# A change to a kernel

A Trainium2 kernel in raw Bass. Each change is traced through the code before it is run; then its result is given, and at the end why.

## The inputs

From the reference program:

~~~python
D_MODEL = 1024
BATCH = 1
SEQ = 512
DEPTH = 2
ATTN_HEADS = 8
HEAD_DIM = 64
ATTN_WIDTH = ATTN_HEADS * HEAD_DIM
DILATED_PATTERNS = ((128, 1), (512, 4), (2048, 16))
REL_BUCKETS = 32
REL_MAX_DISTANCE = 1024
SSD_HEADS = 16
SSD_HEADDIM = 64
SSD_INNER = SSD_HEADS * SSD_HEADDIM
SSD_GROUPS = 2
SSD_STATE = 128
SSD_XBC = SSD_INNER + 2 * SSD_GROUPS * SSD_STATE
SSD_CONV = 7
SSD_CHUNK = 128
SC_WIDTH = 512
SC_CONV = 3
MIX_WIDTH = ATTN_WIDTH + SSD_INNER + SC_WIDTH
N_IN = 3 * ATTN_WIDTH + SSD_INNER + SSD_XBC + 2 * SSD_HEADS + 3 * SC_WIDTH
D_FF = 2816
FFN_CONV = 3
EPS = 1e-6
NEG_INF = -1e30
kernel_name = "hybrid_dilated_ssd_shortconv_encoder"
_drawn_inputs = setup_inputs
def setup_inputs(seed: int = 0) -> dict:
    key = jax.random.key(seed)
    ks = jax.random.split(key, 24)
    nrm = lambda k, shape: jax.random.normal(k, shape, jnp.float32)
    dt0 = jnp.exp(jax.random.uniform(ks[8], (DEPTH, 2, SSD_HEADS), jnp.float32,
                                     math.log(1e-3), math.log(1e-1)))
    return {
        "x": nrm(ks[0], (BATCH, SEQ, D_MODEL)),
        "rel_table": 0.5 * nrm(ks[1], (REL_BUCKETS, ATTN_HEADS)),
        "norm1_g": 1.0 + 0.1 * nrm(ks[2], (DEPTH, D_MODEL)),
        "w_in": nrm(ks[3], (DEPTH, D_MODEL, N_IN)) * D_MODEL ** -0.5,
        "q_norm_g": 1.0 + 0.1 * nrm(ks[4], (DEPTH, HEAD_DIM)),
        "k_norm_g": 1.0 + 0.1 * nrm(ks[5], (DEPTH, HEAD_DIM)),
        "ssd_conv_w": nrm(ks[6], (DEPTH, SSD_CONV, SSD_XBC)) * SSD_CONV ** -0.5,
        "ssd_conv_b": 0.01 * nrm(ks[7], (DEPTH, SSD_XBC)),
        "ssd_dt_bias": dt0 + jnp.log(-jnp.expm1(-dt0)),
        "ssd_a_log": jnp.log(jax.random.uniform(ks[9], (DEPTH, 2, SSD_HEADS), jnp.float32, 1.0, 16.0)),
        "ssd_d": 1.0 + 0.1 * nrm(ks[10], (DEPTH, SSD_HEADS)),
        "ssd_norm_g": 1.0 + 0.1 * nrm(ks[11], (DEPTH, SSD_INNER)),
        "sc_conv_w": nrm(ks[12], (DEPTH, SC_CONV, SC_WIDTH)) * SC_CONV ** -0.5,
        "sc_conv_b": 0.01 * nrm(ks[13], (DEPTH, SC_WIDTH)),
        "w_out": nrm(ks[14], (DEPTH, MIX_WIDTH, D_MODEL)) * MIX_WIDTH ** -0.5,
        "norm2_g": 1.0 + 0.1 * nrm(ks[15], (DEPTH, D_MODEL)),
        "ffn_w_up": nrm(ks[16], (DEPTH, D_MODEL, 2 * D_FF)) * D_MODEL ** -0.5,
        "ffn_conv_w": nrm(ks[17], (DEPTH, FFN_CONV, 2 * D_FF)) * FFN_CONV ** -0.5,
        "ffn_conv_b": 0.01 * nrm(ks[18], (DEPTH, 2 * D_FF)),
        "ffn_w_down": nrm(ks[19], (DEPTH, D_FF, D_MODEL)) * D_FF ** -0.5,
    }
def setup_inputs(seed=0):
    import zlib
    import numpy as np
    out = dict(_drawn_inputs(seed))
    spreads = {}
    factors = {'q_norm_g': 6.744,
     'k_norm_g': 5.996,
     'ssd_conv_b': 3.958,
     'sc_conv_b': 8.0,
     'ffn_conv_b': 6.478}
    for name, (base, spread) in spreads.items():
        noise = np.random.default_rng([zlib.crc32(name.encode()), seed]).standard_normal(out[name].shape)
        drawn = base * np.exp(spread * noise) if base else spread * noise
        out[name] = __import__('jax').numpy.asarray(drawn.astype(out[name].dtype))
    for name, factor in factors.items():
        out[name] = (out[name] * factor).astype(out[name].dtype)
    return out
~~~

## The kernel

This version passes the check below. Parts that the changes do not touch are left out, as marked.

~~~python
import math
from contextlib import ExitStack
import numpy as np
import concourse.bass as bass
from concourse import mybir
F32, F32R = mybir.dt.float32, mybir.dt.float32r
ACT, ALU = mybir.ActivationFunctionType, mybir.AluOpType
P = 128
D_MODEL, SEQ, DEPTH = 1024, 512, 2
HEADS, HEAD_DIM = 8, 64
PATTERNS = ((128, 1), (512, 4), (2048, 16))
BUCKETS, MAX_DISTANCE = 32, 1024
SSD_HEADS, SSD_GROUPS = 16, 2
SSD_TAPS, D_FF = 7, 2816
EPS, NEG = 1e-6, -1e30
ATTN_W, SSD_W, SC_W = 512, 1024, 512
KT = D_MODEL // P
QT = SEQ // P
CHUNK = KT * P
FF_T = D_FF // P
DOWN_C = -(-FF_T // KT)
DIR = 32
REL = 2 * SEQ
TOEP = 2 * SEQ - P
COPIES = P // 8 + 7
C_XBC, C_QK, C_V, C_Z, C_SC = 0, 12, 20, 24, 32
C_DT = 44
_at = 0
def _cols(n):
    global _at
    _at += n
    return _at - n
PA_N1, PA_N2, PA_QG, PA_KG = _cols(KT), _cols(KT), _cols(1), _cols(1)
PA_CONV7, PA_D, PA_SNG = _cols(12 * 8), _cols(8), _cols(8)
PA_SC, PA_FF = _cols(4 * 4), _cols(2 * FF_T * 4)
PA_DTB, PA_ALOG = _cols(64), _cols(64)
PA_N = _at
CONSTS = ("ident", "ones", "le", "ge", "gt", "lt", "headones")
OUT_ORDER = [(m, j) for j in range(2) for m in range(6)] + [(m, j) for m in (6, 7) for j in range(2)]
XBC_ORDER = (8, 9, 10, 11, 0, 1, 2, 3, 4, 5, 6, 7)
CHUNKS = ([("qk", n) for n in range(8)] + [("dt", 0)] + [("v", j) for j in range(4)] + [("xbc", n) for n in XBC_ORDER]
          + [("sc", j) for j in range(12)] + [("z", t) for t in range(8)] + [("o1", m) for m in range(8)]
          + [("o2", m) for m in range(8)] + [("up", j) for j in range(2 * FF_T)] + [("dn", i) for i in range(DOWN_C * KT)])
NCH = len(CHUNKS)
POS = {c: i for i, c in enumerate(CHUNKS)}
SLOTS = CHUNKS[POS["sc", 0]:POS["o2", 0]]
TILES = ([("qk", n) for n in range(8)] + [("dt", 0)] + [("xbc", n) for n in XBC_ORDER] + [("sc", j) for j in range(12)]
         + [("z", t) for t in range(8)] + [("o1", m) for m in range(8)] + [("o2", h) for h in range(16)] + [("up", j) for j in range(2 * FF_T)] + [("down", m) for m in range(KT)])
def _tile_banks():
    place, used, last = {}, {0: 0, 1: 0, 7: 0}, 1
    for kind, i in TILES:
        if kind in ("xbc", "o2", "up"):
            last = (1, 7, 0)[{"xbc": XBC_ORDER.index(i) if kind == "xbc" else 0, "o2": i, "up": i + 1}[kind] % 3]
        elif kind == "down":
            last = (1, 0, 1, 0, 1, 0, 7, 1)[i]
        else:
            last = 1 - last % 7
        place[kind, i] = last, used[last]
        used[last] += 1
    return place, used
TILE_BANK, BANK_USES = _tile_banks()
XBC_BANK7 = sum(TILE_BANK["xbc", n][0] == 7 for n in XBC_ORDER)
UNITS = 4 * HEADS
PAIRS = UNITS // 2
BLOCKS_BEFORE = [11 * (p + 1) // 2 for p in range(PAIRS)]
LAST_PAIR = {n: min(p for p in range(PAIRS) if BLOCKS_BEFORE[p] >= KT * n) for n in range(1, 12)}
R_ROW = SSD_HEADS
def head_of(u):
    return 2 * (u // 8) + u % 2, u % 8 // 2
GROUP_AT = (2, 13)
SEG_AT = {GROUP_AT[h // 8] + h % 8 + (1 if h % 8 < 3 else 2): h for h in range(SSD_HEADS)}
WEIGH_AT = {GROUP_AT[h // 8] + 2 + h % 8: h for h in range(SSD_HEADS)}
PAIR_AT = {GROUP_AT[t // 4] + 4 + 2 * (t % 4): t for t in range(SSD_HEADS // 2)}
NORMS = ("norm1", "ssd0", "ssd1", "norm2")
class Count:
    def __init__(self, handle, per, now):
        self.handle, self.per, self.now = handle, per, now
    def at(self, k):
        return self.handle, self.now[0] * self.per + k
class Steps:
    def __init__(self, eng, sem):
        self.eng, self.sem, self.n = eng, sem, 0
    def __call__(self, ins):
        ins.then_inc(self.sem, 1)
        self.n += 1
        self.eng.wait_ge(self.sem, self.n)
def build_trunk(nc, a):
    ctx = ExitStack()
    now = [0]
    def sb(name, shape, dt=F32):
        return ctx.enter_context(nc.sbuf_tensor(f"sb_{name}", shape, dt))
    def region(name, kb, *parts):
        found = {}
        for n, at, shape, dt in parts:
            assert at * 1024 + 4 * math.prod(shape[1:]) <= kb * 1024, n
            with ExitStack() as st:
                if at:
                    st.enter_context(nc.sbuf_tensor(f"pad_{n}", [P, int(at * 256)], F32))
                found[n] = st.enter_context(nc.sbuf_tensor(f"sb_{n}", shape, dt))
        sb(name, [P, int(kb * 256)])
        return found
    def sem(name, per=0):
        return Count(ctx.enter_context(nc.semaphore(name)), per, now)
    X = sb("x_stream", [P, KT, SEQ])
    CON = sb("constants", [P, len(CONSTS), P])
    con = {n: CON[:, i, :] for i, n in enumerate(CONSTS)}
    PAR = sb("params", [P, DEPTH, PA_N])
    EPSC = sb("eps_columns", [P, 2])
    W = sb("w_raw", [P, 2, CHUNK])
    WHI = sb("w_hi", [P, 2, CHUNK], F32R)
    WLO = sb("w_lo", [P, 2, CHUNK], F32R)
    T = sb("t_normed", [P, 2, SEQ])
    SQ = sb("squares", [P, 2, SEQ])
    RS = sb("rstd", [P, 2, SEQ])
    RSTD, RSTD2 = RS[:, 0, :], RS[:, 1, :]
    RCOL = sb("rstd_columns", [P, QT])
    DT = sb("dt", [P, QT, 64])
    DA = sb("dt_a", [P, 2, QT, DIR])
    SM = sb("small", [P, 4, QT * 64])
    EW = sb("decays", [P, QT, P])
    WS = sb("state_weights", [P, QT, 64])
    AS = SM[:, 0, :].rearrange("p (c n) -> p c n", n=64)
    NEGMAX = sb("neg_max", [P, 4])
    DEN = sb("softmax_sums", [P, 4])
    RDEN = sb("softmax_recips", [P, 4])
# ... lines 126 to 129 left out
    HHI, HLO, SQS = rh["h_hi"], rh["h_lo"], rh["sq_ssd"]
# ... lines 131 to 150 left out
    Q, K, XC, BC, V, QKSQ = (rm[n] for n in ("q_raw", "k_raw", "xc", "bc", "v", "qk_sq"))
    PTS, S, PR, BIAS = (rm[n] for n in ("probs_t", "scores", "probs", "bias_t"))
    QHI, QLO, KHI, KLO = (rm[n] for n in ("q_high", "q_low", "k_high", "k_low"))
    XT, SIN, BT, ER, EA, E = (rm[n] for n in ("x_tok", "s_in", "b_tok", "exp_rows", "exp_cs", "e"))
    HEAD_E = (E[:, 0, :, :], E[:, 1, :, :], rm["e_third"][:, :, :], SQ[:, :, :])
    SCC, CX, SCA, SCP, Z = (rm[n] for n in ("sc_c", "sc_cx", "sc_acc", "sc_prod", "z"))
    FHI, FLO, FG, FV, FS, FP = (rm[n] for n in ("ff_hi", "ff_lo", "ff_gate", "ff_val", "ff_silu", "ff_prod"))
    def mixed(part, k):
        if k < 8:
            return rm[f"m{part}_{('at', 'sc')[k // 4]}"][:, k % 4, :]
        return (rh[f"m{part}_ssd0"] if k < 12 else rm[f"m{part}_ssd1"])[:, k % 4, :]
    def conv_tile(n):
        return XC[:, n, :] if n < 8 else BC[:, n - 8, :]
    BANK = ctx.enter_context(nc.psum_tensor("banks", [P, 8, SEQ], F32))
    def bank(i):
        return BANK[:, i, :]
    CB = BANK[:, 2:4, :]
    scratch = nc.dram_tensor("bias_rows", [HEADS, COPIES, REL], F32).ap()
    sum_rows = nc.dram_tensor("sum_rows", [2, 2 * DIR, SEQ], F32).ap()
# ... lines 170 to 175 left out
    rows_landed = [sem(f"rows_landed{i}", 64) for i in range(4)]
# ... lines 177 to 197 left out
    at_tr, at_ptc = sem("at_tr", UNITS), sem("at_ptc", UNITS)
    at_pv, at_hi, at_lo = sem("at_pv", UNITS), sem("at_hi", 4), sem("at_lo", 4)
    dt_tr, dt_x, dt_e, dt_w, dt_ln, a_exp, dt_done, lndt_done, da_done = (
        sem(n, 1) for n in ("dt_tr", "dt_x", "dt_e", "dt_w", "dt_ln", "a_exp", "dt_done", "lndt_done", "da_done"))
    cs_mm, cs_row, cs_exp, cs_tr, cs_col, dec_mm, dec_exp, ws_done = (
        sem(n, 1) for n in ("cs_mm", "cs_row", "cs_exp", "cs_tr", "cs_col", "dec_mm", "dec_exp", "ws_done"))
    tok_tr, tok_copied = sem("tok_tr", 10), sem("tok_copied", 10)
    sin_first = sem("sin_first", 4)
    cb_mm, cb_done, xs_done, st_mm, sin_done = sem("cb_mm", 2), sem("cb_done", 4), sem("xs_done", 12), sem("st_mm", 12), sem("sin_done", 8)
    seg_done, e_done, g_done, y_mm = (
        sem(n, SSD_HEADS) for n in ("seg_done", "e_done", "g_done", "y_mm"))
    gs_done = sem("gs_done", SSD_HEADS // 2)
    yo_mm, y_read, t_read, z_copied, y_comb = (sem(n, 8) for n in ("yo_mm", "y_read", "t_read", "z_copied", "y_comb"))
    z_done = sem("z_done", 2)
    ff_tap, ff_silu, ff_hi, ff_lo = sem("ff_tap", 2 * FF_T), sem("ff_silu_done", FF_T), sem("ff_hi_done", FF_T), sem("ff_lo_done", FF_T)
    def dt_raw(n):
        return W[:, n % 2, 0:KT * 64].rearrange("p (k c) -> p k c", c=64)
    def dt_parts(n, part):
        return WHI[:, n % 2, :].rearrange("p (k c) -> p k c", c=P)[:, :, 64 * part:64 * part + 64]
    def head_e(h):
        return HEAD_E[h % 4]
    def par(col, n=1):
        return PAR[:, now[0], col:col + n]
    def x_sum(m, half):
        b, n = TILE_BANK["o2", 2 * m + half]
        return evac[b].at(n + 1)
    def column(d, h):
        return d * DIR + h
    def direction_chunk(j):
        d, i = j % 2, j // 2
        return d, (i if d == 0 else QT - 1 - i)
    block = ctx.enter_context(nc.Block())
    @block.sync
    def _(sp):
        x_rows = a["x_t"].rearrange("(k p) s -> p k s", p=P)
        par_rows = a["params"].rearrange("l p n -> p l n")
        def load_x(i):
            sp.dma_start(X[:, 2 * i:2 * i + 2, :], x_rows[:, 2 * i:2 * i + 2, :]).then_inc(x_landed[i].handle, 16)
        sp.dma_start(PAR[:, :, 0:PA_CONV7], par_rows[:, :, 0:PA_CONV7]).then_inc(gains_landed.handle, 16)
        load_x(0)
        def bias(h):
            rows = bass.AP(scratch.tensor, h * COPIES * REL + P - 1, [[REL - 8, P // 8], [REL - 1, 8], [1, TOEP]])
            sp.dma_start(BIAS[:, h % 4, :], rows)\
                .then_inc(bias_landed[h % 4].handle, 16)
        def load(pos, src, row, n=CHUNK):
            g = now[0] * NCH + pos
            if g >= 2:
                sp.wait_ge(w_lo.handle, g - 1)
            sp.dma_start(W[:, g % 2, 0:n], src[row, :, 0:n]).then_inc(w_landed[g % 2].handle, 16)
        def store_rows():
            def rows(which, c):
                return bass.AP(sum_rows.tensor, which * 2 * DIR * SEQ + P * c, [[SEQ, DIR], [DIR * SEQ, 2], [1, P]])
            sp.wait_ge(*cs_row.at(1))
            for c in range(QT):
                sp.dma_start(rows(0, c), T[DIR * c:DIR * c + DIR, 0, 0:2 * P].rearrange("p (d l) -> p d l", l=P))\
                    .then_inc(rows_stored.handle, 16)
            sp.wait_ge(*cs_exp.at(1))
            for c in range(QT):
                sp.dma_start(rows(1, c), ER[DIR * c:DIR * c + DIR, 0:2 * P].rearrange("p (d l) -> p d l", l=P))\
                    .then_inc(rows_stored.handle, 16)
        def head_rows(h):
            grp, n = h // 8, h % 8
            if h == 0:
                sp.wait_ge(*rows_stored.at(16 * 2 * QT))
                sp.wait_ge(*at_pv.at(UNITS))
            if n % 4 == 3:
                sp.wait_ge(*st_mm.at(6 * grp + 6))
            if h >= 4:
                sp.wait_ge(*y_mm.at(2 * ((h - 4) // 2) + 2))
            rows = bass.AP(sum_rows.tensor, h * SEQ, [[0, P], [DIR * SEQ, 2], [1, SEQ]])
            sp.dma_start(head_e(h), rows).then_inc(rows_landed[h % 4].handle, 16)
        def pair_exps(t):
            if t >= 2:
                sp.wait_ge(*y_read.at(t - 1))
            for d in range(2):
                rows = bass.AP(sum_rows.tensor, (2 * DIR + DIR * d + 2 * t) * SEQ + (P, 0)[d], [[SEQ, 2], [0, 64], [1, SEQ - P]])
                sp.dma_start(EA[:, t % 2, d, :], rows).then_inc(ea_landed[t % 2].handle, 16)
# ... lines 275 to 326 left out
    def _(pool):
        g = nc.gpsimd
        def w_low(n):
            pool.wait_ge(w_hi.handle, n + 1)
            if n % NCH == POS["dt", 0]:
                g.tensor_tensor(dt_parts(n, 1), dt_raw(n), dt_parts(n, 0).bitcast(F32), ALU.subtract).then_inc(w_lo.handle, 1)
                return
            g.tensor_tensor(WLO[:, n % 2, :], W[:, n % 2, :], WHI[:, n % 2, :].bitcast(F32), ALU.subtract).then_inc(w_lo.handle, 1)
        def low_after(kind, i):
            n = now[0] * NCH + POS[kind, i] + 2
            if (kind, i) == ("o2", 0):
                pool.wait_ge(w_lo.handle, n)
            if n < DEPTH * NCH:
                w_low(n)
        def sum_squares(grp):
            pool.wait_ge(*y_sq.at(4 * grp + 4))
            g.tensor_tensor(SQS[:, 0:2, :], SQS[:, 0:2, :], SQS[:, 2:4, :], ALU.add).then_inc(y_tree.handle, 1)
            pool.wait_ge(*y_tree.at(2 * grp + 1))
            g.tensor_tensor(SQS[:, 0, :], SQS[:, 0, :], SQS[:, 1, :], ALU.add).then_inc(y_tree.handle, 1)
        def scale_states(n):
            grp, j = n // 6, n % 6
            d, c = direction_chunk(j)
            col = column(d, 8 * grp)
            pool.wait_ge(*ws_done.at(1))
            pool.wait_ge(*tok_copied.at(5 * grp + 5))
            if j >= 2:
                pool.wait_ge(*st_mm.at(n - 1))
            g.tensor_tensor(SQ[:, j % 2, :].rearrange("p (h e) -> p h e", e=64), XT[:, c, :].rearrange("p (h e) -> p h e", e=64),
                            WS[:, c, col:col + 8].unsqueeze(2).to_broadcast([P, 8, 64]), ALU.mult).then_inc(xs_done.handle, 1)
        def add_directions(h):
            pool.wait_ge(*g_done.at(h + 1))
            g.tensor_tensor(head_e(h)[:, 0, :], head_e(h)[:, 0, :], head_e(h)[:, 1, :], ALU.add).then_inc(gs_done.handle, 1)
        def add_backward(t):
            pool.wait_ge(*y_read.at(t + 1))
            g.tensor_tensor(XC[:, t, 0:SEQ - P], XC[:, t, 0:SEQ - P], T[:, 1, 0:SEQ - P], ALU.add).then_inc(t_read.handle, 1)
        def gate(t):
            pool.wait_ge(*t_read.at(t + 1))
            pool.wait_ge(*z_done.at(t // 4 + 1))
            g.tensor_tensor(XC[:, t, :], XC[:, t, :], Z[:, t % 4, :], ALU.mult).then_inc(y_comb.handle, 1)
        w_low(0)
        w_low(1)
        for layer in range(DEPTH):
            now[0] = layer
            for pos in range(POS["sc", 0]):
                low_after(*CHUNKS[pos])
                if layer == 0 and CHUNKS[pos] == ("qk", 2):
                    pool.wait_ge(bias_row.handle, 2)
                    g.dma_start(scratch[:, :, :], rm["bias_row"][:, :].unsqueeze(1).to_broadcast([HEADS, COPIES, REL]))\
                        .then_inc(bias_stored.handle, 16)
            for s, (kind, i) in enumerate(SLOTS):
                if kind == "sc" and i % 3 == 2:
                    t = i // 3
                    pool.wait_ge(*sc_hi.at(t + 1))
                    g.tensor_tensor(rm["ml_sc"][:, t, :], SCP[:, :], rm["mh_sc"][:, t, :].bitcast(F32), ALU.subtract)\
                        .then_inc(sc_lo.handle, 1)
                for grp in range(SSD_GROUPS):
                    if 0 <= s - GROUP_AT[grp] < 3:
                        for j in range(2):
                            scale_states(6 * grp + 2 * (s - GROUP_AT[grp]) + j)
                if s in WEIGH_AT and WEIGH_AT[s] % 2 == 0:
                    add_directions(WEIGH_AT[s])
                if s in PAIR_AT:
                    add_backward(PAIR_AT[s])
                if s in (16, 17):
                    gate(2 * (s - 16))
                    gate(2 * (s - 16) + 1)
                if s in (20, 21, 22):
                    gate(s - 16)
                if s == 24:
                    gate(7)
# ... lines 397 to 400 left out
            for j in range(2 * FF_T):
                low_after("up", j)
                if j % 2 == 1:
                    t = j // 2
                    pool.wait_ge(*ff_hi.at(t + 1))
                    g.tensor_tensor(FLO[:, t, :], FP[:, :], FHI[:, t, :].bitcast(F32), ALU.subtract).then_inc(ff_lo.handle, 1)
            for i in range(DOWN_C * KT):
                low_after("dn", i)
    @block.scalar
    def _(act):
        sc = nc.scalar
        def w_high(n):
            act.wait_ge(w_landed[n % 2].handle, 16 * (n // 2 + 1))
            if n % NCH == POS["dt", 0]:
                sc.activation(dt_parts(n, 0), dt_raw(n), ACT.Copy).then_inc(w_hi.handle, 1)
                return
            sc.activation(WHI[:, n % 2, :], W[:, n % 2, :], ACT.Copy).then_inc(w_hi.handle, 1)
        def high_after(kind, i):
            act.wait_ge(*w_used.at(POS[kind, i] + 1))
            n = now[0] * NCH + POS[kind, i] + 2
            if n < DEPTH * NCH:
                w_high(n)
        def norm_high(norm, k):
            sc.activation(HHI[:, k, :], X[:, k, :], ACT.Copy, scale=par((PA_N1, PA_N2)[norm] + k)).then_inc(n_hi.handle, 1)
        def norm_square(norm, k):
            if k >= 3:
                act.wait_ge(*sq_added.at(7 * norm + k - 2))
            sc.activation(bank(4 + k % 2) if k else SQ[:, 0, :], X[:, k, :], ACT.Square).then_inc(sq_done.handle, 1)
        def first_square(k):
            sc.activation(QKSQ[:, k, :], X[:, k, :], ACT.Square).then_inc(sq_done.handle, 1)
        def root(name, src, mean_scale):
            n = NORMS.index(name)
            act.wait_ge(*ss_done.at(n + 1))
            dst = (RSTD, RSTD2, rm["rstd_ssd1"][:, :], RSTD)[n]
            sc.activation(dst, src, ACT.Ln, bias=EPSC[:, 0:1], scale=mean_scale).then_inc(ln_done.handle, 1)
            act.wait_ge(*ln_done.at(n + 1))
            sc.activation(dst, dst, ACT.Exp, scale=-0.5).then_inc(root_done.handle, 1)
        def scan_square(t):
            act.wait_ge(*y_comb.at(t + 1))
            if t >= 4:
                act.wait_ge(*ss_done.at(NORMS.index("ssd0") + 1))
            sc.activation(SQS[:, t % 4, :], XC[:, t, :], ACT.Square).then_inc(y_sq.handle, 1)
        def scan_high(t):
            act.wait_ge(*y_comb.at(t + 1))
            sc.activation(mixed("h", 8 + t), XC[:, t, :], ACT.Copy, scale=par(PA_SNG + t)).then_inc(y_hi.handle, 1)
        def qk_root_of(n):
            act.wait_ge(*qk_ss.at(n + 1))
            sc.activation(QKSQ[:, n, :], bank(6 + n % 2), ACT.Ln, bias=EPSC[:, 1 - n // 4:2 - n // 4],
                          scale=1.0 if n < 4 else 1.0 / HEAD_DIM).then_inc(qk_ln.handle, 1)
            act.wait_ge(*qk_ln.at(n + 1))
            sc.activation(QKSQ[:, n, :], QKSQ[:, n, :], ACT.Exp, scale=-0.5).then_inc(qk_root.handle, 1)
        def split_high(n):
            act.wait_ge(*qk_norm.at(n + 1))
            sc.activation((QHI, KHI)[n // 4][:, n % 4, :], (Q, K)[n // 4][:, n % 4, :], ACT.Copy).then_inc(qk_high.handle, 1)
        def centre_tap(i):
            n = XBC_ORDER[i]
            b, _ = TILE_BANK["xbc", n]
            col = PA_CONV7 + 8 * n
            act.wait_ge(*xbc_scaled.at(i + 1))
            sc.activation(conv_tile(n), bank(b), ACT.Identity, bias=par(col + 7), scale=par(col + 3)).then_inc(tap_first.handle, 1)
        def at_soft(u):
            act.wait_ge(*at_neg.at(u + 1))
            if u >= 4:
                act.wait_ge(*at_tr.at(u - 3))
            sc.activation(PR[:, u % 4, :], S[:, u % 2, :], ACT.Exp, bias=NEGMAX[:, u % 4:u % 4 + 1], scale=-1.0,
                          accum_out=DEN[:, u % 4:u % 4 + 1]).then_inc(at_exp.handle, 1)
        def at_evac(u):
            act.wait_ge(*at_tr.at(u + 1))
            if u >= 4:
                act.wait_ge(*at_pv.at(u - u % 2 - 2))
            sc.activation(PTS[:, u % 4, :, :], bank(4 + u % 2).rearrange("p (j i) -> p j i", i=P), ACT.Copy).then_inc(at_ptc.handle, 1)
        def head_exp(h):
            act.wait_ge(*seg_done.at(h + 1))
            sc.activation(head_e(h), head_e(h), ACT.Exp).then_inc(e_done.handle, 1)
        def gate_silu(last):
            for i in (last - 1, last):
                b, n = TILE_BANK["z", i]
                act.wait_ge(*evac[b].at(n + 1))
            sc.activation(Z[:, :, :], Z[:, :, :], ACT.Silu).then_inc(z_done.handle, 1)
            sc.preload_act_table_set("natural_log_exp_and_others")
        def at_out(t):
            act.wait_ge(*at_pv.at(8 * t + 8))
            sc.activation(rm["mh_at"][:, t, :], bank(6), ACT.Copy).then_inc(at_hi.handle, 1)
        act.wait_ge(eps_done.handle, 2)
        for layer in range(DEPTH):
# ... lines 486 to 516 left out
            act.wait_ge(par_landed.handle, 16)
            sc.activation(SM[:, 1, :], SM[:, 1, :], ACT.Exp).then_inc(dt_e.handle, 1)
            sc.activation(par(PA_ALOG, 64), par(PA_ALOG, 64), ACT.Exp).then_inc(a_exp.handle, 1)
            sc.activation(RCOL[:, :], bank(6).rearrange("p (c n) -> p c n", n=P)[:, :, R_ROW], ACT.Copy).then_inc(r_col.handle, 1)
            act.wait_ge(*dt_w.at(1))
            sc.activation(SM[:, 3, :], SM[:, 2, :], ACT.Ln).then_inc(dt_ln.handle, 1)
            high_after("v", 2)
            act.wait_ge(*dt_done.at(1))
            sc.activation(SM[:, 2, :], SM[:, 2, :], ACT.Ln).then_inc(lndt_done.handle, 1)
            high_after("v", 3)
            act.wait_ge(*r_col.at(1))
# ... lines 528 to 656 left out
    def _(dve):
        v = nc.vector
        step = Steps(dve, dve_step.handle)
        v.memset(EPSC[:, 0:1], EPS).then_inc(eps_done.handle, 1)
        v.memset(EPSC[:, 1:2], EPS * HEAD_DIM).then_inc(eps_done.handle, 1)
        def setup():
            for r in range(2):
                dve.wait_ge(bias_mm.handle, r + 1)
                v.tensor_tensor(rm["bias_row"][:, 512 * r:512 * r + 512], BANK[0:HEADS, 4 + r, :],
                                rm["log_count"][:, 512 * r:512 * r + 512], ALU.add).then_inc(bias_row.handle, 1)
            dve.wait_ge(par_landed.handle, 16)
        def norm_low(norm, k):
            dve.wait_ge(*n_hi.at(KT * norm + k + 1))
            v.scalar_tensor_tensor(HLO[:, k, :], X[:, k, :], par((PA_N1, PA_N2)[norm] + k), HHI[:, k, :].bitcast(F32),
                                   ALU.mult, ALU.subtract).then_inc(n_lo.handle, 1)
        def norm_add(norm, k):
            dve.wait_ge(*sq_done.at(KT * norm + k + 1))
            if k >= 2:
                dve.wait_ge(*sq_added.at(7 * norm + k - 1))
            v.tensor_tensor(SQ[:, 0, :], bank(4 + k % 2), SQ[:, 0, :], ALU.add).then_inc(sq_added.handle, 1)
        def first_add(k):
            dve.wait_ge(*sq_done.at(k + 1))
            if k >= 2:
                dve.wait_ge(*sq_added.at(k - 1))
            v.tensor_tensor(SQ[:, 0, :], SQ[:, 0, :] if k >= 2 else QKSQ[:, 0, :], QKSQ[:, k, :], ALU.add).then_inc(sq_added.handle, 1)
        def scan_low(t):
            dve.wait_ge(*y_hi.at(t + 1))
            v.scalar_tensor_tensor(mixed("l", 8 + t), XC[:, t, :], par(PA_SNG + t), mixed("h", 8 + t).bitcast(F32),
                                   ALU.mult, ALU.subtract).then_inc(y_lo.handle, 1)
        def low_after(kind, i):
            n = now[0] * NCH + POS[kind, i] + 2
            dve.wait_ge(w_hi.handle, n + 1)
            dve.wait_ge(w_lo.handle, n)
            v.tensor_tensor(WLO[:, n % 2, :], W[:, n % 2, :], WHI[:, n % 2, :].bitcast(F32), ALU.subtract).then_inc(w_lo.handle, 1)
        def root_ready(name):
            dve.wait_ge(*root_done.at(NORMS.index(name) + 1))
        def xbc_scale(i):
            b, _ = TILE_BANK["xbc", XBC_ORDER[i]]
            dve.wait_ge(*w_used.at(POS["xbc", XBC_ORDER[i]] + 1))
            v.tensor_tensor(bank(b), bank(b), RSTD, ALU.mult).then_inc(xbc_scaled.handle, 1)
# ... lines 697 to 713 left out
        def qk_scale(n):
            src = (Q, K)[n // 4][:, n % 4, :]
            dve.wait_ge(*qk_root.at(n + 1))
            dve.wait_ge(*evac[TILE_BANK["qk", n][0]].at(TILE_BANK["qk", n][1] + 1))
            v.scalar_tensor_tensor(src, src, par((PA_QG, PA_KG)[n // 4]), QKSQ[:, n, :], ALU.mult, ALU.mult)\
                .then_inc(qk_norm.handle, 1)
        def split_low(n):
            dve.wait_ge(*qk_high.at(n + 1))
            v.tensor_tensor((QLO, KLO)[n // 4][:, n % 4, :], (Q, K)[n // 4][:, n % 4, :], (QHI, KHI)[n // 4][:, n % 4, :].bitcast(F32),
                            ALU.subtract).then_inc(qk_low.handle, 1)
        def at_neg_max(u):
            h, qt = head_of(u)
            dve.wait_ge(*at_qk.at(u + 1))
            dve.wait_ge(*bias_landed[h % 4].at(16 * (h // 4 + 1)))
            if u >= 2:
                dve.wait_ge(*at_exp.at(u - 1))
            at = SEQ - P - P * qt
            v.tensor_tensor_reduce(S[:, u % 2, :], bank(2 + u % 2), BIAS[:, h % 4, at:at + SEQ], scale=-1.0, scalar=3e38,
                                   op0=ALU.add, op1=ALU.min, accum_out=NEGMAX[:, u % 4:u % 4 + 1]).then_inc(at_neg.handle, 1)
        def at_normalize(u):
            dve.wait_ge(*at_exp.at(u + 1))
            col = slice(u % 4, u % 4 + 1)
            step(v.reciprocal(RDEN[:, col], DEN[:, col]))
            v.tensor_scalar(PR[:, u % 4, :], PR[:, u % 4, :], RDEN[:, col], None, ALU.mult).then_inc(at_p.handle, 1)
        def at_low(t):
            dve.wait_ge(*at_hi.at(t + 1))
            v.tensor_tensor(rm["ml_at"][:, t, :], bank(6), rm["mh_at"][:, t, :].bitcast(F32), ALU.subtract).then_inc(at_lo.handle, 1)
        def chunks(x):
            return x.rearrange("p (c l) -> p c l", l=P)
        def seg(h):
            dve.wait_ge(*rows_landed[h % 4].at(16 * (h // 4 + 1)))
            for d in range(2):
                for c in range(QT):
                    at = slice(P * c, P * c + P)
                    ins = v.tensor_scalar(head_e(h)[:, d, at], head_e(h)[:, d, at], AS[:, c, column(d, h):column(d, h) + 1], 80.0,
                                          ALU.subtract, ALU.min)
            ins.then_inc(seg_done.handle, 1)
        def weigh(h):
            dve.wait_ge(*e_done.at(h + 1))
            v.tensor_tensor(head_e(h), head_e(h), CB[:, :, :], ALU.mult).then_inc(g_done.handle, 1)
        def combine(t):
            dve.wait_ge(*y_mm.at(2 * t + 2))
            step(v.scalar_tensor_tensor(XC[:, t, :], XC[:, t, :], par(PA_D + t), bank(6 + t % 2), ALU.mult, ALU.add))
            dve.wait_ge(*yo_mm.at(t + 1))
            dve.wait_ge(*ea_landed[t % 2].at(32 * (t // 2 + 1)))
            spans = (slice(P, SEQ), slice(0, SEQ - P))
            if t:
                dve.wait_ge(*t_read.at(t))
            for d in range(2):
                step(v.tensor_tensor(T[:, d, spans[d]], BANK[:, 4 + d, spans[d]], EA[:, t % 2, d, :], ALU.mult))
            v.tensor_tensor(XC[:, t, spans[0]], XC[:, t, spans[0]], T[:, 0, spans[0]], ALU.add).then_inc(y_read.handle, 1)
        def mask_products(grp):
            dve.wait_ge(*cb_mm.at(grp + 1))
            for d in range(2):
                v.tensor_tensor(chunks(CB[:, d, :]), chunks(bank(6)), con[("le", "ge")[d]].unsqueeze(1).to_broadcast([P, QT, P]),
                                ALU.mult).then_inc(cb_done.handle, 1)
        def state_in(n):
            grp, j = n // 6, n % 6
            (d, c), i = direction_chunk(j), j // 2
            dve.wait_ge(*(t_read.at(4) if grp else rows_stored.at(16 * 2 * QT)))
            col = 64 + column(d, 8 * grp)
            dve.wait_ge(*(sin_first.at(2 * grp + j - 1) if j < 4 else sin_done.at(4 * grp + j - 3)))
            step(v.tensor_tensor(T[:, d, :].rearrange("p (h e) -> p h e", e=64), SIN[:, d, i - 1, :].rearrange("p (h e) -> p h e", e=64),
                                 EW[:, c, col:col + 8].unsqueeze(2).to_broadcast([P, 8, 64]), ALU.mult))
            dve.wait_ge(*st_mm.at(n + 1))
            v.tensor_tensor(SIN[:, d, i, :], bank(4 + d), T[:, d, :], ALU.add).then_inc(sin_done.handle, 1)
        for layer in range(DEPTH):
            now[0] = layer
# ... lines 782 to 802 left out
            dve.wait_ge(*w_used.at(POS["dt", 0] + 1))
            v.scalar_tensor_tensor(T[:, 0, :], bank(b), con["ident"][:, R_ROW:R_ROW + 1], RSTD, ALU.add, ALU.mult).then_inc(evac[b].handle, 1)
            qk_scale(6)
            split_low(4)
# ... lines 807 to 817 left out
            step(v.tensor_scalar(SM[:, 1, :], SM[:, 0, :], 0.0, None, ALU.min))
            v.tensor_tensor(SM[:, 1, :], SM[:, 1, :], dtf, ALU.subtract).then_inc(dt_x.handle, 1)
            dve.wait_ge(*dt_e.at(1))
            v.tensor_scalar(SM[:, 2, :], SM[:, 1, :], 1.0, None, ALU.add).then_inc(dt_w.handle, 1)
            dve.wait_ge(*dt_w.at(1))
            step(v.tensor_scalar(SM[:, 0, :], SM[:, 2, :], 1.0, None, ALU.subtract))
# ... lines 824 to 830 left out
            step(v.tensor_tensor(dtf, dtf, SM[:, 3, :], ALU.add))
            v.tensor_scalar(SM[:, 2, :], dtf, 1e-37, None, ALU.max).then_inc(dt_done.handle, 1)
            dve.wait_ge(*a_exp.at(1))
            for d in range(2):
# ... lines 835 to 858 left out
            for s, (kind, i) in enumerate(SLOTS):
                if s == 0:
                    at_low(3)
                    dve.wait_ge(*dec_exp.at(1))
                    v.tensor_tensor(WS[:, :, :], EW[:, :, 0:64], DT[:, :, :], ALU.mult).then_inc(ws_done.handle, 1)
                if s == 1:
                    dve.wait_ge(*cs_tr.at(1))
                    dve.wait_ge(*lndt_done.at(1))
                    for d in range(2):
                        step(v.tensor_tensor(AS[:, :, DIR * d:DIR * d + DIR], BANK[:, 3, P * d:P * d + P].rearrange("p (c n) -> p c n", n=DIR),
                                             SM[:, 2, :].rearrange("p (c n) -> p c n", n=64)[:, :, DIR * d:DIR * d + DIR], ALU.subtract))
                    dve.sem_inc(cs_col.handle, 1)
                if s in SEG_AT:
                    seg(SEG_AT[s])
                for grp in range(SSD_GROUPS):
                    if s == GROUP_AT[grp] + 1:
                        mask_products(grp)
                    if 0 <= s - GROUP_AT[grp] - 1 < 3:
                        for j in range(2 * (s > GROUP_AT[grp] + 1)):
                            state_in(6 * grp + 2 * (s - GROUP_AT[grp] - 1) + j)
                b, n = TILE_BANK[kind, i]
                if kind == "sc" and i % 3 == 0:
                    dve.wait_ge(*w_used.at(POS[kind, i] + 1))
# ... lines 882 to 894 left out
                    v.tensor_tensor(bank(b), bank(b), RSTD, ALU.mult).then_inc(sca_scaled.handle, 1)
                    dve.wait_ge(*sca_scaled.at(t + 1))
                    v.tensor_tensor(SCP[:, :], bank(b), SCA[:, :], ALU.mult).then_inc(evac[b].handle, 1)
                if kind == "o1":
                    dve.wait_ge(*w_used.at(POS[kind, i] + 1))
                    v.tensor_tensor(X[:, i, :], bank(b), X[:, i, :], ALU.add).then_inc(evac[b].handle, 1)
                if s in WEIGH_AT:
                    weigh(WEIGH_AT[s])
                low_after(kind, i)
                if s in PAIR_AT:
                    combine(PAIR_AT[s])
                if kind == "sc" and i % 3 == 1:
                    t = i // 3
                    dve.wait_ge(*cx_tap.at(t + 1))
                    for tp, o in ((0, -1), (2, 1)):
                        lo, hi = max(0, -o), SEQ - max(0, o)
                        v.scalar_tensor_tensor(SCA[:, lo:hi], CX[:, lo + o:hi + o], par(PA_SC + 4 * t + tp), SCA[:, lo:hi],
                                               ALU.mult, ALU.add).then_inc(sca_done.handle, 1)
                        dve.wait_ge(*sca_done.at(2 * t + 1 + tp // 2))
                if kind == "z":
# ... lines 915 to 928 left out
            for m in range(KT):
                b1, n1 = TILE_BANK["o1", m]
                dve.wait_ge(*evac[b1].at(n1 + 1))
                for half in range(2):
# ... lines 933 to 936 left out
                    if half:
                        dve.wait_ge(*x_sum(m, 0))
                    v.tensor_tensor(X[:, m, :], bank(b), X[:, m, :], ALU.add).then_inc(evac[b].handle, 1)
                    if m == KT - 1 and half == 0:
                        norm_low(1, 4)
# ... lines 942 to 967 left out
            for m in range(KT):
                b, n = TILE_BANK["down", m]
                dve.wait_ge(*w_used.at(POS["dn", DOWN_C * m + DOWN_C - 1] + 1))
                v.tensor_tensor(X[:, m, :], bank(b), X[:, m, :], ALU.add).then_inc(evac[b].handle, 1)
                if layer + 1 < DEPTH:
                    now[0] = layer + 1
# ... lines 974 to 978 left out
    def _(pe):
        mm, transpose = nc.tensor.matmul, nc.tensor.transpose
        def bias_rows():
            pe.wait_ge(setup_landed.handle, 48)
            for r in range(2):
                mm(BANK[0:HEADS, 4 + r, :], rm["table"][:, :], rm["onehot"][:, 512 * r:512 * r + 512], start=True, stop=True)\
                    .then_inc(bias_mm.handle, 1)
        def products(out, whi, wlo, hhi, hlo, start, stop):
            mm(out, whi, hhi, start=start, stop=False)
            mm(out, whi, hlo, start=False, stop=False)
            return mm(out, wlo, hhi, start=False, stop=stop)
        def tile_bank(kind, i):
            b, k = TILE_BANK[kind, i]
            if now[0] or k:
                pe.wait_ge(*evac[b].at(k))
            return b
        def weights(kind, i):
            pe.wait_ge(*w_lo.at(POS[kind, i] + 1))
            return (now[0] * NCH + POS[kind, i]) % 2
        def block_of(kind, i, k, width=P):
            s = weights(kind, i) if k == 0 else (now[0] * NCH + POS[kind, i]) % 2
            b = tile_bank(kind, i) if k == 0 else TILE_BANK[kind, i][0]
            at = slice(width * k, width * k + P)
            ins = products(bank(b), WHI[:, s, at], WLO[:, s, at], HHI[:, k, :], HLO[:, k, :], k == 0, k == KT - 1)
            if k == KT - 1:
                ins.then_inc(w_used.handle, 1)
        def tile(kind, i, width=P):
            for k in range(KT):
                block_of(kind, i, k, width)
        def dt_tile():
            s, b = weights("dt", 0), tile_bank("dt", 0)
            for k in range(KT):
                at = slice(P * k, P * k + P)
                mm(bank(b), WHI[:, s, at], HHI[:, k, :], start=k == 0, stop=False)
                ins = mm(bank(b), WHI[:, s, at], HLO[:, k, :], start=False, stop=k == KT - 1)
            ins.then_inc(w_used.handle, 1)
        def norm_sum(norm):
            pe.wait_ge(*sq_added.at(7 * norm + 7))
            mm(bank(6), con["ones"], SQ[:, 0, :], start=True, stop=True).then_inc(ss_done.handle, 1)
        def scan_sum(grp):
            pe.wait_ge(*y_tree.at(2 * grp + 2))
            if grp == 0:
                pe.wait_ge(*y_read.at(7))
            else:
                pe.wait_ge(*root_done.at(NORMS.index("ssd0") + 1))
            mm(bank(6), con["ones"], SQS[:, 0, :], start=True, stop=True).then_inc(ss_done.handle, 1)
        def qk_sum(n):
            b, k = TILE_BANK["qk", n]
            pe.wait_ge(*qk_sq.at(n + 1))
            if n >= 2:
                pe.wait_ge(*qk_ln.at(n - 1))
            elif n == 0:
                pe.wait_ge(*root_done.at(1))
            mm(bank(6 + n % 2), con["headones"], QKSQ[:, n, :], start=True, stop=True).then_inc(qk_ss.handle, 1)
        def values(j):
            s = weights("v", j)
            for c in range(QT):
                at = slice(P * c, P * c + P)
                for k in range(2):
                    cols = slice(512 * k, 512 * k + 512)
                    ins = products(bank(2 + c), HHI[:, 2 * j + k, at], HLO[:, 2 * j + k, at], WHI[:, s, cols], WLO[:, s, cols],
                                   j == 0 and k == 0, j == 3 and k == 1)
            ins.then_inc(w_used.handle, 1)
        def qk_pair(p):
            if p:
                pe.wait_ge(*at_neg.at(2 * p))
            for n, (qs, ks) in enumerate(((QHI, KHI), (QLO, KHI), (QHI, KLO))):
                for u in (2 * p, 2 * p + 1):
                    h, qt = head_of(u)
                    hs = slice(64 * (h % 2), 64 * (h % 2) + 64)
                    ins = mm(bank(2 + u % 2), qs[hs, h // 2, P * qt:P * qt + P], ks[hs, h // 2, :], start=n == 0, stop=n == 2)
                    if n == 2:
                        ins.then_inc(at_qk.handle, 1)
        def turn(u):
            pe.wait_ge(*at_p.at(u + 1))
            if u >= 2:
                pe.wait_ge(*at_ptc.at(u - 1))
            for j in range(QT):
                ins = transpose(BANK[:, 4 + u % 2, P * j:P * j + P], PR[:, u % 4, P * j:P * j + P], con["ident"])
            ins.then_inc(at_tr.handle, 1)
        def pv(p):
            t, qt = p // 4, p % 4
            pe.wait_ge(*at_ptc.at(2 * p + 2))
            if t and qt == 0:
                pe.wait_ge(*at_lo.at(t))
            for j in range(QT):
                for u in (2 * p, 2 * p + 1):
                    h, half = 2 * t + u % 2, 64 * (u % 2)
                    ins = mm(BANK[half:half + 64, 6, P * qt:P * qt + P], V[:, j, 64 * h:64 * h + 64], PTS[:, u % 4, j, :],
                             start=j == 0, stop=j == QT - 1)
                    if j == QT - 1:
                        ins.then_inc(at_pv.handle, 1)
# ... lines 1071 to 1083 left out
        def to_tokens(grp):
            pe.wait_ge(*silu_done.at(2 + grp))
            if grp:
                pe.wait_ge(*y_read.at(4))
                pe.wait_ge(*g_done.at(8))
            else:
                pe.wait_ge(*cs_exp.at(1))
# ... lines 1091 to 1101 left out
        def chunk_products(grp):
            pe.wait_ge(*tok_copied.at(5 * grp + 5))
            for c in range(QT):
                at = slice(P * c, P * c + P)
                ins = mm(BANK[:, 6, at], BC[:, grp, at], BC[:, 2 + grp, at], start=True, stop=True)
            ins.then_inc(cb_mm.handle, 1)
        def chunk_state(n):
            grp, j = n // 6, n % 6
            d, c = direction_chunk(j)
            pe.wait_ge(*xs_done.at(n + 1))
            if j >= 2:
                pe.wait_ge(*(sin_first.at(2 * grp + j - 1) if j < 4 else sin_done.at(4 * grp + j - 3)))
            mm(bank(4 + d), BT[:, c, :], SQ[:, j % 2, :], start=True, stop=True).then_inc(st_mm.handle, 1)
        def within(t):
            pe.wait_ge(*gs_done.at(t + 1))
            pe.wait_ge(*g_done.at(2 * t + 2))
            if t % 4 == 0:
                pe.wait_ge(*cb_done.at(2 * (t // 4) + 2))
            if t >= 2:
                pe.wait_ge(*y_read.at(t - 1))
            for c in range(QT):
                for h, d in ((2 * t, 0), (2 * t + 1, 0), (2 * t + 1, 1)):
                    half = 64 * (h % 2)
                    ins = mm(BANK[half:half + 64, 6 + t % 2, P * c:P * c + P], XT[:, c, 64 * (h % 8):64 * (h % 8) + 64],
                             head_e(h)[:, d, P * c:P * c + P], start=d == 0, stop=d == h % 2)
                    if c == QT - 1 and d == h % 2:
                        ins.then_inc(y_mm.handle, 1)
        def from_states(t):
            grp, at = t // 4, slice(P * (t % 4), P * (t % 4) + P)
            pe.wait_ge(*sin_first.at(2 * grp + 2))
            pe.wait_ge(*sin_done.at(4 * grp + 4))
            if t:
                pe.wait_ge(*y_read.at(t))
            for i in range(QT - 1):
                for d in range(2):
                    c = i + 1 if d == 0 else QT - 2 - i
                    ins = mm(BANK[:, 4 + d, P * c:P * c + P], SIN[:, d, i, at], BC[:, 2 + grp, P * c:P * c + P],
                             start=True, stop=True)
            ins.then_inc(yo_mm.handle, 1)
        def output_first(m):
            s, b = weights("o1", m), tile_bank("o1", m)
            for k in range(KT):
                at = slice(P * k, P * k + P)
                ins = products(bank(b), WHI[:, s, at], WLO[:, s, at], mixed("h", k), mixed("l", k), k == 0, k == KT - 1)
            ins.then_inc(w_used.handle, 1)
# ... lines 1147 to 1254 left out
def _blocks(w, n_blocks):
    layers, rows, cols = w.shape
    k = rows // P
    chunks = -(-k // n_blocks)
    b = w.reshape(layers, k, P, cols // P, P).transpose(0, 3, 2, 1, 4)
    if chunks * n_blocks != k:
        b = np.concatenate([b, np.zeros(b.shape[:3] + (chunks * n_blocks - k, P), b.dtype)], axis=3)
    b = b.reshape(layers, cols // P, P, chunks, n_blocks * P).transpose(0, 1, 3, 2, 4)
    return np.ascontiguousarray(b.reshape(layers, cols // P * chunks, P, n_blocks * P))
def _bias_constants():
    rel = np.arange(REL) - (SEQ - 1)
    n = np.abs(rel)
    nb = BUCKETS // 2
    exact = nb // 2
    large = exact + (np.log(np.maximum(n, 1).astype(np.float32) / exact) / math.log(MAX_DISTANCE / exact)
                     * (nb - exact)).astype(np.int32)
    bucket = np.where(rel > 0, nb, 0) + np.where(n < exact, n, np.minimum(large, nb - 1))
    onehot = (np.arange(BUCKETS)[:, None] == bucket[None, :]).astype(np.float32)
    count = sum(((n % d == 0) & (n // d <= w // 2 // d)).astype(np.int32) for w, d in PATTERNS)
    log_count = np.where(count > 0, np.log(np.maximum(count, 1)), NEG).astype(np.float32)
    return onehot, np.ascontiguousarray(np.broadcast_to(log_count, (HEADS, REL)))
def _constants():
    i, j = np.arange(P)[:, None], np.arange(P)[None, :]
    made = {"ident": i == j, "ones": i >= 0 * j, "le": i <= j, "ge": i >= j, "gt": i > j, "lt": i < j,
            "headones": i // HEAD_DIM == j // HEAD_DIM}
    return np.ascontiguousarray(np.stack([made[n] for n in CONSTS], axis=1).astype(np.float32))
def kernel(x, rel_table, norm1_g, w_in, q_norm_g, k_norm_g, ssd_conv_w, ssd_conv_b, ssd_dt_bias, ssd_a_log, ssd_d,
# ... lines 1282 to 1289 left out
    sc = np.stack([_blocks(m, KT) for m in (wc, wxin, wb)], axis=2).reshape(DEPTH, 12, P, CHUNK)
    win = np.concatenate([_blocks(wx, KT), _blocks(wq, KT), _blocks(wk, KT), v_chunks, _blocks(wz, KT), sc], axis=1)
    def padded(m):
        m = m.reshape(m.shape[:-1] + (2, SSD_HEADS))
        m = np.concatenate([m, np.zeros(m.shape[:-1] + (DIR - SSD_HEADS,), m.dtype)], axis=-1)
        return m.reshape(m.shape[:-2] + (2 * DIR,))
    wd = padded(wdt).reshape(DEPTH, 2, 4, P, 64).transpose(0, 1, 3, 2, 4).reshape(DEPTH * 2, P, 256)
    up = np.stack(np.split(_blocks(f(ffn_w_up), KT), 2, axis=1), axis=2)
    def columns(m):
        return m.reshape(DEPTH, m.shape[1], -1, P).transpose(0, 3, 2, 1)
    def rows(m):
        return np.broadcast_to(m[:, None, :], (DEPTH, P, m.shape[-1]))
# ... lines 1302 to 1326 left out
    aps = {n: nc.dram_tensor(n, m.shape, mybir.dt.from_np(m.dtype), kind="ExternalInput").ap() for n, m in arrays.items()}
    aps["out_t"] = nc.dram_tensor("out_t", (D_MODEL, SEQ), F32, kind="ExternalOutput").ap()
# ... lines 1329 to 1332 left out
~~~

## The check

Each version is built for the chip and then run in the instruction-level simulator with its race detector on. The run must end, and the outputs must be finite and agree with the reference within bounds. A version can fail by a data race, a semaphore race, a deadlock, NaN or inf, wrong values, a read of memory that it has not written, or a refusal by the build. The simulator fills memory that was never written with NaN and refuses most reads of bytes that still belong to an earlier tile. The race detector takes semaphore waits and drains, with what follows from them, as order. Queue order serves between TensorE's matmuls and transposes, except in the row-tile case below; on another engine it does not order a compute instruction's write after an earlier compute instruction's read, whatever the distance. It also counts as data races, when nothing orders them, two engines on one PSUM bank and 32-partition quadrant, reads included; two matmuls from different row tiles of one tiling mode into one bank and quadrant; and two Pool instructions in which different Q7 cores both read or both write the same 16 partitions, the cores being counted from each operand's start partition. A wait on an engine's compute instruction covers its earlier compute instructions. Most reads of SBUF or PSUM bytes last written under another tensor's name are refused, padding included.

## Change 1, to the kernel above

~~~diff
--- before.py
+++ after.py
@@ -204,9 +204,8 @@
     tok_tr, tok_copied = sem("tok_tr", 10), sem("tok_copied", 10)
     sin_first = sem("sin_first", 4)
     cb_mm, cb_done, xs_done, st_mm, sin_done = sem("cb_mm", 2), sem("cb_done", 4), sem("xs_done", 12), sem("st_mm", 12), sem("sin_done", 8)
-    seg_done, e_done, g_done, y_mm = (
-        sem(n, SSD_HEADS) for n in ("seg_done", "e_done", "g_done", "y_mm"))
-    gs_done = sem("gs_done", SSD_HEADS // 2)
+    e_done, g_done, y_mm = (sem(n, SSD_HEADS) for n in ("e_done", "g_done", "y_mm"))
+    gs_done = sem("gs_done", SSD_HEADS)
     yo_mm, y_read, t_read, z_copied, y_comb = (sem(n, 8) for n in ("yo_mm", "y_read", "t_read", "z_copied", "y_comb"))
     z_done = sem("z_done", 2)
     ff_tap, ff_silu, ff_hi, ff_lo = sem("ff_tap", 2 * FF_T), sem("ff_silu_done", FF_T), sem("ff_hi_done", FF_T), sem("ff_lo_done", FF_T)
@@ -353,9 +352,6 @@
                 pool.wait_ge(*st_mm.at(n - 1))
             g.tensor_tensor(SQ[:, j % 2, :].rearrange("p (h e) -> p h e", e=64), XT[:, c, :].rearrange("p (h e) -> p h e", e=64),
                             WS[:, c, col:col + 8].unsqueeze(2).to_broadcast([P, 8, 64]), ALU.mult).then_inc(xs_done.handle, 1)
-        def add_directions(h):
-            pool.wait_ge(*g_done.at(h + 1))
-            g.tensor_tensor(head_e(h)[:, 0, :], head_e(h)[:, 0, :], head_e(h)[:, 1, :], ALU.add).then_inc(gs_done.handle, 1)
         def add_backward(t):
             pool.wait_ge(*y_read.at(t + 1))
             g.tensor_tensor(XC[:, t, 0:SEQ - P], XC[:, t, 0:SEQ - P], T[:, 1, 0:SEQ - P], ALU.add).then_inc(t_read.handle, 1)
@@ -383,8 +379,6 @@
                     if 0 <= s - GROUP_AT[grp] < 3:
                         for j in range(2):
                             scale_states(6 * grp + 2 * (s - GROUP_AT[grp]) + j)
-                if s in WEIGH_AT and WEIGH_AT[s] % 2 == 0:
-                    add_directions(WEIGH_AT[s])
                 if s in PAIR_AT:
                     add_backward(PAIR_AT[s])
                 if s in (16, 17):
@@ -470,8 +464,13 @@
                 act.wait_ge(*at_pv.at(u - u % 2 - 2))
             sc.activation(PTS[:, u % 4, :, :], bank(4 + u % 2).rearrange("p (j i) -> p j i", i=P), ACT.Copy).then_inc(at_ptc.handle, 1)
         def head_exp(h):
-            act.wait_ge(*seg_done.at(h + 1))
-            sc.activation(head_e(h), head_e(h), ACT.Exp).then_inc(e_done.handle, 1)
+            act.wait_ge(*rows_landed[h % 4].at(16 * (h // 4 + 1)))
+            act.wait_ge(*cs_col.at(1))
+            for d in range(2):
+                for c in range(QT):
+                    at = slice(P * c, P * c + P)
+                    ins = sc.activation(head_e(h)[:, d, at], head_e(h)[:, d, at], ACT.Exp, bias=AS[:, c, column(d, h):column(d, h) + 1])
+            ins.then_inc(e_done.handle, 1)
         def gate_silu(last):
             for i in (last - 1, last):
                 b, n = TILE_BANK["z", i]
@@ -740,17 +739,12 @@
             v.tensor_tensor(rm["ml_at"][:, t, :], bank(6), rm["mh_at"][:, t, :].bitcast(F32), ALU.subtract).then_inc(at_lo.handle, 1)
         def chunks(x):
             return x.rearrange("p (c l) -> p c l", l=P)
-        def seg(h):
-            dve.wait_ge(*rows_landed[h % 4].at(16 * (h // 4 + 1)))
-            for d in range(2):
-                for c in range(QT):
-                    at = slice(P * c, P * c + P)
-                    ins = v.tensor_scalar(head_e(h)[:, d, at], head_e(h)[:, d, at], AS[:, c, column(d, h):column(d, h) + 1], 80.0,
-                                          ALU.subtract, ALU.min)
-            ins.then_inc(seg_done.handle, 1)
         def weigh(h):
             dve.wait_ge(*e_done.at(h + 1))
-            v.tensor_tensor(head_e(h), head_e(h), CB[:, :, :], ALU.mult).then_inc(g_done.handle, 1)
+            v.scalar_tensor_tensor(head_e(h), head_e(h), 3e38, CB[:, :, :], ALU.min, ALU.mult).then_inc(g_done.handle, 1)
+        def add_directions(h):
+            dve.wait_ge(*g_done.at(h + 1))
+            v.tensor_tensor(head_e(h)[:, 0, :], head_e(h)[:, 0, :], head_e(h)[:, 1, :], ALU.add).then_inc(gs_done.handle, 1)
         def combine(t):
             dve.wait_ge(*y_mm.at(2 * t + 2))
             step(v.scalar_tensor_tensor(XC[:, t, :], XC[:, t, :], par(PA_D + t), bank(6 + t % 2), ALU.mult, ALU.add))
@@ -865,11 +859,9 @@
                     dve.wait_ge(*cs_tr.at(1))
                     dve.wait_ge(*lndt_done.at(1))
                     for d in range(2):
-                        step(v.tensor_tensor(AS[:, :, DIR * d:DIR * d + DIR], BANK[:, 3, P * d:P * d + P].rearrange("p (c n) -> p c n", n=DIR),
-                                             SM[:, 2, :].rearrange("p (c n) -> p c n", n=64)[:, :, DIR * d:DIR * d + DIR], ALU.subtract))
+                        step(v.tensor_tensor(AS[:, :, DIR * d:DIR * d + DIR], SM[:, 2, :].rearrange("p (c n) -> p c n", n=64)[:, :, DIR * d:DIR * d + DIR],
+                                             BANK[:, 3, P * d:P * d + P].rearrange("p (c n) -> p c n", n=DIR), ALU.subtract))
                     dve.sem_inc(cs_col.handle, 1)
-                if s in SEG_AT:
-                    seg(SEG_AT[s])
                 for grp in range(SSD_GROUPS):
                     if s == GROUP_AT[grp] + 1:
                         mask_products(grp)
@@ -901,6 +893,8 @@
                 if s in WEIGH_AT:
                     weigh(WEIGH_AT[s])
                 low_after(kind, i)
+                if s in WEIGH_AT:
+                    add_directions(WEIGH_AT[s])
                 if s in PAIR_AT:
                     combine(PAIR_AT[s])
                 if kind == "sc" and i % 3 == 1:
@@ -1113,18 +1107,17 @@
                 pe.wait_ge(*(sin_first.at(2 * grp + j - 1) if j < 4 else sin_done.at(4 * grp + j - 3)))
             mm(bank(4 + d), BT[:, c, :], SQ[:, j % 2, :], start=True, stop=True).then_inc(st_mm.handle, 1)
         def within(t):
-            pe.wait_ge(*gs_done.at(t + 1))
-            pe.wait_ge(*g_done.at(2 * t + 2))
+            pe.wait_ge(*gs_done.at(2 * t + 2))
             if t % 4 == 0:
                 pe.wait_ge(*cb_done.at(2 * (t // 4) + 2))
             if t >= 2:
                 pe.wait_ge(*y_read.at(t - 1))
             for c in range(QT):
-                for h, d in ((2 * t, 0), (2 * t + 1, 0), (2 * t + 1, 1)):
+                for h in (2 * t, 2 * t + 1):
                     half = 64 * (h % 2)
                     ins = mm(BANK[half:half + 64, 6 + t % 2, P * c:P * c + P], XT[:, c, 64 * (h % 8):64 * (h % 8) + 64],
-                             head_e(h)[:, d, P * c:P * c + P], start=d == 0, stop=d == h % 2)
-                    if c == QT - 1 and d == h % 2:
+                             head_e(h)[:, 0, P * c:P * c + P], start=True, stop=True)
+                    if c == QT - 1:
                         ins.then_inc(y_mm.handle, 1)
         def from_states(t):
             grp, at = t // 4, slice(P * (t % 4), P * (t % 4) + P)
~~~

### Trace

1. The diff, hunk by hunk.
 - Semaphores: `seg_done` goes, and `gs_done` has a per-layer count of 16 instead of 8.
 - Pool: `add_directions` and its slot call go.
 - ACT: `head_exp` waits on `rows_landed` and `cs_col`, then issues eight 128-column `Exp` with bias `AS[:, c, column(d, h)]`.
 - DVE helpers: `seg` goes, `weigh` becomes (E min 3e38) * CB, and `add_directions` arrives.
 - DVE slot 1: the subtraction giving `AS` is reversed.
 - DVE slot loop: the `seg` call goes.
 - DVE slot loop: `add_directions` follows `low_after`, for every head.
 - PE: `within` waits on `gs_done` 2t+2 and issues one matmul per head and chunk, reading half 0 with start and stop set.

2. Semaphore totals. `WEIGH_AT` covers slots 4 to 11 for heads 0 to 7 and slots 15 to 22 for heads 8 to 15. `SLOTS` has 12+8+8 = 28 entries, so all sixteen heads occur. `gs_done` gets 16 increments per layer, matching its base. `within(0)` waits for 2, `within(3)` for 8, `within(7)` for 16. In layer 1 the base is 16, so `within(0)` waits for 18. Only DVE increments it. The counts agree.

3. Is `AS` ready when ACT reads it? The two `step` calls wait for their subtractions, and `dve.sem_inc(cs_col.handle, 1)` comes after those waits. A sequencer increment is not a completion signal by itself, but here completion has already been waited for. `rows_landed[h % 4]` reaches 16 for heads 0 to 3, 32 for 4 to 7 and 64 for 12 to 15, as `seg` required. Both inputs are ready.

4. Does anything overwrite `AS` under ACT? It is `SM[:, 0, :]`, rewritten in the next layer by DVE. DVE has passed `weigh(15)`, which waits for `e_done` 16, so all the bias reads are complete. This closes.

5. The sign. Before, the argument was row - (cs - ln dt). Now `AS` is ln dt - cs, and the ACT adds it. `SM[:, 2, :]` is SBUF and `BANK[:, 3, ...]` is the only PSUM input, so the operand swap is legal. The unclamped argument is the same.

6. In-place accesses. The eight ACT instructions touch disjoint blocks, and the increment on the last covers the earlier ones. `weigh` waits for `e_done`, and `add_directions` waits for `g_done` h+1, which closes its read after write on DVE. PE then waits for `gs_done`. The half 1 read by DVE is also covered by that count.

7. Slot reuse. `head_rows(4)` overwrites `E[:, 0]` after `y_mm` 2. Those increments follow PE reads, which follow `gs_done` 2. For head 7 the buffer is `SQ`. Pool writes `SQ` again in `scale_states(6)` after `tok_copied` 10. PE `to_tokens(1)` waits for `y_read` 4, hence `combine(3)` and `y_mm` 8, before the transposes that copy depends on. The Pool wait removed with `add_directions` is therefore not needed here.

8. CB. `to_tokens(1)` still waits for `g_done` 8 before its work. `add_directions` reads no PSUM, so it adds no use of banks 2 and 3. `mask_products` waits for `cb_mm`, behind PE and `tok_copied`, so the removed `seg` wait on the landed rows is not its protection.

9. PE sums. Even heads formerly accumulated only the pre-added half 0, and odd heads accumulated both. Now every head is pre-added. Each matmul has `start=True, stop=True` and writes one 128-column block. Clearing bits in the bank does not erase earlier blocks, as the Trainium skill's PSUM page states, and nothing accumulates later. The sums agree.

10. Could the new place after `low_after` close a cycle? `weigh(1)` sits in slot 5, where the tile wait already precedes it. `add_directions(1)` additionally needs the weight load and ACT split for slot 7. The first dependent `combine(0)` is in slot 6, after `low_after`. The calls of `load`, `head_rows`, `head_exp` and `within` lie in left-out lines, so a cycle cannot be shown. The printed lines give none.

11. How large is the exponent? Before, `80.0, ALU.subtract, ALU.min` bounded it to exp(80), about 5.5e34. Now `Exp` receives it unbounded. On the masked side the difference of running sums is positive. Rates exp(a_log) lie in 1 to 16 and dt0 in 1e-3 to 1e-1, and the dt projection has about unit variance, raising mean dt to about 1.6 dt0. With rate 12 and dt0 0.06, 128 steps give about 128*12*0.06*1.6 = 147. The fp32 exponential overflows above about 88.7. With 32 direction and head pairs per layer, some draws reach this. `head_exp` therefore writes inf into E.

12. Does the inf reach an output? `weigh` takes min(inf, 3e38) = 3e38, and CB is exactly 0 there after `mask_products`, so the product is 0. On the unmasked side the argument is at most about ln dt, so the values agree. The outputs would be finite and correct. The inf nevertheless stands in SBUF as the result of an ACT instruction and is an input to DVE. The check lists inf on the way as a failure. The passing code avoids even a harmless -inf through `1e-37, None, ALU.max` before its `Ln`, and uses `NEG` = -1e30 for masks.

13. Legality. The bias is a [P, 1] fp32 column, and `weigh` has one SBUF and one PSUM tensor with a constant. Both are allowed, and no SBUF allocation grows.

14. Weighing. Ordering, counts and algebra close on the printed lines, with the unseen queue order a small deadlock risk. The one certain new event is the overflow of `Exp` on the masked side, repaired only one instruction later. Were intermediates not judged, the 3e38 clamp would carry the version through. The forecast is narrowly that the infinity in `head_exp` is met first.

Verdict before the run: it produces NaN or inf (chance of passing: 45 in 100).

### Result

The version produced NaN or inf.

~~~text
NonfiniteError: dt.float32@sb_e_third_set:[[1024, 128], [1, 128]]_acted has 135 nonfinite elements, 0.823974609375%
~~~

## Trying a fix

Steps 11 and 12 found this: `Exp` on ACT overflows on the masked side. The 135 nonfinite elements, 0.824% of a 128 by 128 block, stand in `sb_e_third_set`, `HEAD_E[2]`. The argument must be bounded before `Exp`; ACT can do so with `Relu`, without restoring the DVE pass.

~~~diff
--- before.py
+++ after.py
@@ -205,5 +205,6 @@
     sin_first = sem("sin_first", 4)
     cb_mm, cb_done, xs_done, st_mm, sin_done = sem("cb_mm", 2), sem("cb_done", 4), sem("xs_done", 12), sem("st_mm", 12), sem("sin_done", 8)
-    e_done, g_done, y_mm = (sem(n, SSD_HEADS) for n in ("e_done", "g_done", "y_mm"))
+    seg_done, e_done, g_done, y_mm = (
+        sem(n, SSD_HEADS) for n in ("seg_done", "e_done", "g_done", "y_mm"))
     gs_done = sem("gs_done", SSD_HEADS)
     yo_mm, y_read, t_read, z_copied, y_comb = (sem(n, 8) for n in ("yo_mm", "y_read", "t_read", "z_copied", "y_comb"))
@@ -470,6 +471,9 @@
                 for c in range(QT):
                     at = slice(P * c, P * c + P)
-                    ins = sc.activation(head_e(h)[:, d, at], head_e(h)[:, d, at], ACT.Exp, bias=AS[:, c, column(d, h):column(d, h) + 1])
-            ins.then_inc(e_done.handle, 1)
+                    ins = sc.activation(head_e(h)[:, d, at], head_e(h)[:, d, at], ACT.Relu, bias=AS[:, c, column(d, h):column(d, h) + 1],
+                                        scale=-1.0)
+            ins.then_inc(seg_done.handle, 1)
+            act.wait_ge(*seg_done.at(h + 1))
+            sc.activation(head_e(h), head_e(h), ACT.Exp, scale=-1.0).then_inc(e_done.handle, 1)
         def gate_silu(last):
             for i in (last - 1, last):
@@ -742,5 +746,5 @@
         def weigh(h):
             dve.wait_ge(*e_done.at(h + 1))
-            v.scalar_tensor_tensor(head_e(h), head_e(h), 3e38, CB[:, :, :], ALU.min, ALU.mult).then_inc(g_done.handle, 1)
+            v.scalar_tensor_tensor(head_e(h), head_e(h), 64.0, CB[:, :, :], ALU.mult, ALU.mult).then_inc(g_done.handle, 1)
         def add_directions(h):
             dve.wait_ge(*g_done.at(h + 1))
@@ -860,6 +864,7 @@
                     dve.wait_ge(*lndt_done.at(1))
                     for d in range(2):
-                        step(v.tensor_tensor(AS[:, :, DIR * d:DIR * d + DIR], SM[:, 2, :].rearrange("p (c n) -> p c n", n=64)[:, :, DIR * d:DIR * d + DIR],
-                                             BANK[:, 3, P * d:P * d + P].rearrange("p (c n) -> p c n", n=DIR), ALU.subtract))
+                        step(v.scalar_tensor_tensor(AS[:, :, DIR * d:DIR * d + DIR], BANK[:, 3, P * d:P * d + P].rearrange("p (c n) -> p c n", n=DIR),
+                                                    math.log(64.0), SM[:, 2, :].rearrange("p (c n) -> p c n", n=64)[:, :, DIR * d:DIR * d + DIR],
+                                                    ALU.add, ALU.subtract))
                     dve.sem_inc(cs_col.handle, 1)
                 for grp in range(SSD_GROUPS):
~~~

`AS` becomes cs - ln dt + ln 64, `Relu` gives max(ln 64 - argument, 0), and `Exp` of its negative lies in 0 to 1. `weigh` multiplies by 64, so values below the bound return unchanged; the unmasked side stays below it unless dt passes 64. `seg_done` gets one increment per head and orders the in-place pair. Risks are the table set serving `Relu`, slight rounding, and a race or deadlock that the infinity hid. Chance of passing: 82 in 100.

The patched version passed the check.

The run confirms that the bounded argument passes: `Relu` then `Exp`, with the factor 64 in `weigh`, agrees within bounds and shows no race or deadlock (not run on a chip). The patch cures the fault for the check. It gives up the swapped operands of `AS` and the single ACT pass, which becomes eight `Relu`, a `seg_done` wait and one `Exp` per head; DVE stays free of `seg`. No hunk was tested alone.

## Why change 1 failed

The rule comes from the message: what an ACT instruction writes is itself judged for finiteness, whether or not a later instruction clamps or masks it. Before the change, `80.0, ALU.subtract, ALU.min` in `seg` bounded the argument, so `Exp` wrote at most about 5.5e34, and the zeros of `CB` removed the masked entries. By the code's arithmetic, an inf from `Exp` would become 3e38 in `weigh` and then 0; a chip was not run.

On a chip. Only the checker objects to this; by the code and the pages no harm to the result on a chip follows (not run).

The trace in hindsight. The forecast was right. Steps 11 and 12 decided it: the bound of 80 was lost before `Exp`, and the later clamp does not undo the nonfinite write. Step 12 reads more into the check than it prints: the check lists NaN or inf as a failure and does not say "on the way". Only the message shows that an intermediate write is judged. Step 14 calls the overflow certain, although step 11 had only estimated it.

The rate and dt0 in step 11 were picked examples, so the overflow was an estimate until the message confirmed it.

Step 7 leaned on the partly left-out body of `to_tokens`, and step 10 left a deadlock open because the callers are not printed. The patched version keeps `add_directions` on DVE after `low_after`, `gs_done` at `SSD_HEADS`, and the single-matmul `within`, and its run met neither a race nor a deadlock there.

To carry over. When a change moves a bound from before an `Exp` to after it, compute the largest argument, masked entries included, because the check judges the `Exp` output itself and not only what survives the mask.
